# Filler matmuls on the tensor engine in the two-expert turns of the MoE block loop

A Trainium2 kernel in raw Bass, reviewed for correctness before it was run.

## The reference

~~~python
import jax, jax.numpy as jnp
from jax import lax
import numpy as np
D_MODEL = 1024
BATCH = 1
SEQ = 128
DEPTH = 1
DEC_BATCH = 1
DEC_SEQ = 256
PAST_LEN = 128
GRID_W = 64
N_HEADS_A = 8
HEAD_DIM_A = 64
D_ATT = N_HEADS_A * HEAD_DIM_A
KH_MAX = 8
KW = 16
Q_BLOCK = 128
D_RNN = 512
N_RG_BLOCKS = 8
RG_BLOCK = D_RNN // N_RG_BLOCKS
CONV_W = 4
CONV_PAD = (2, 1)
RG_C = 8.0
N_EXPERTS = 64
TOP_K = 8
N_GROUPS = 8
TOPK_GROUP = 4
D_EXPERT = 256
D_SHARED = 256
ROUTED_SCALE = 2.5
N_MOD = 6
EPS = 1e-6
NEG = -1e30
D_IN = 3 * D_ATT + 2 * D_RNN + 2 * D_MODEL
SPLITS = (D_ATT, 2 * D_ATT, 3 * D_ATT, 3 * D_ATT + D_RNN, 3 * D_ATT + 2 * D_RNN, 3 * D_ATT + 2 * D_RNN + D_MODEL)
kernel_name = "hybrid_natten_rglru_moe_diffusion_step"
def rmsnorm(x, g):
    xf = x.astype(jnp.float32)
    y = xf * lax.rsqrt(jnp.mean(xf * xf, axis=-1, keepdims=True) + EPS)
    return (y * g.astype(jnp.float32)).astype(x.dtype)
def adaln(cvec, w, b):
    m = jax.nn.silu(cvec) @ w + b
    return m.reshape(cvec.shape[0], N_MOD, D_MODEL)
def modulate(h, m, i):
    return h * (1.0 + m[:, i + 1][:, None, :]) + m[:, i][:, None, :]
def dwconv(x, w, b):
    y = lax.conv_general_dilated(x, w[:, None, :], window_strides=(1,), padding=[CONV_PAD],
                                 dimension_numbers=('NWC', 'WIO', 'NWC'), feature_group_count=D_RNN)
    return y + b
def _lin_combine(e1, e2):
    a1, b1 = e1
    a2, b2 = e2
    return a1 * a2, a2 * b1 + b2
def rglru(xc, wa, ba, wx, bx, lam, h0, reverse):
    B, T, _ = xc.shape
    xb = xc.reshape(B, T, N_RG_BLOCKS, RG_BLOCK)
    r = jax.nn.sigmoid((jnp.einsum('btnd,nde->btne', xb, wa).reshape(B, T, D_RNN) + ba).astype(jnp.float32))
    i = jax.nn.sigmoid((jnp.einsum('btnd,nde->btne', xb, wx).reshape(B, T, D_RNN) + bx).astype(jnp.float32))
    log_a = -RG_C * r * jax.nn.softplus(-lam.astype(jnp.float32))
    a = jnp.exp(log_a)
    u = jnp.sqrt(jnp.maximum(1.0 - jnp.exp(2.0 * log_a), 0.0)) * (i * xc.astype(jnp.float32))
    if reverse:
        a, u = jnp.flip(a, 1), jnp.flip(u, 1)
    a_cum, u_cum = lax.associative_scan(_lin_combine, (a, u), axis=1)
    h = a_cum * h0.astype(jnp.float32)[:, None, :] + u_cum
    h_last = h[:, -1]
    if reverse:
        h = jnp.flip(h, 1)
    return h.astype(xc.dtype), h_last.astype(xc.dtype)
def rg_branch(xr, yg, conv_w, conv_b, rg_wa, rg_ba, rg_wx, rg_bx, rg_lam, h0_f, h0_b):
    xc = dwconv(xr, conv_w, conv_b)
    hf, hf_last = rglru(xc, rg_wa[0], rg_ba[0], rg_wx[0], rg_bx[0], rg_lam[0], h0_f, False)
    hb, hb_last = rglru(xc, rg_wa[1], rg_ba[1], rg_wx[1], rg_bx[1], rg_lam[1], h0_b, True)
    return (hf + hb) * jax.nn.gelu(yg), hf_last, hb_last
def merge(o_a, o_b, ga, gb, w_pa, w_pb, w_out):
    return (jax.nn.sigmoid(ga) * (o_a @ w_pa) + jax.nn.sigmoid(gb) * (o_b @ w_pb)) @ w_out
def ctx_attention(q, k, v):
    B, S, H, dh = q.shape
    nb = S // Q_BLOCK
    qb = q.reshape(B, nb, Q_BLOCK, H, dh).transpose(1, 0, 2, 3, 4)
    scale = HEAD_DIM_A ** -0.5
    def block(qi):
        s = jnp.einsum('bqhd,bshd->bhqs', qi, k).astype(jnp.float32) * scale
        p = jax.nn.softmax(s, axis=-1).astype(v.dtype)
        return jnp.einsum('bhqs,bshd->bqhd', p, v)
    o = lax.map(block, qb)
    return o.transpose(1, 0, 2, 3, 4).reshape(B, S, H * dh)
def na_attention(q, k, v, k_ctx, v_ctx, rpb):
    B, T, H, dh = q.shape
    rows = T // GRID_W
    kh = min(KH_MAX, rows)
    qg = q.reshape(B, rows, GRID_W, H, dh)
    kg = k.reshape(B, rows, GRID_W, H, dh)
    vg = v.reshape(B, rows, GRID_W, H, dh)
    r = jnp.arange(rows)
    row_idx = jnp.clip(r - kh // 2, 0, rows - kh)[:, None] + jnp.arange(kh)[None, :]
    k_rows = kg[:, row_idx]
    v_rows = vg[:, row_idx]
    w = jnp.arange(GRID_W)
    col_start = jnp.clip(w - KW // 2, 0, GRID_W - KW)
    col_in = (w[None, :] >= col_start[:, None]) & (w[None, :] < col_start[:, None] + KW)
    drow = row_idx - r[:, None] + (KH_MAX - 1)
    dcol = jnp.clip(w[None, :] - w[:, None], -(KW - 1), KW - 1) + (KW - 1)
    bias = rpb[:, drow[:, None, :, None], dcol[None, :, None, :]]
    scale = HEAD_DIM_A ** -0.5
    s_loc = jnp.einsum('brwhd,brjkhd->bhrwjk', qg, k_rows).astype(jnp.float32) * scale + bias[None].astype(jnp.float32)
    s_loc = jnp.where(col_in[:, None, :], s_loc, NEG)
    s_ctx = jnp.einsum('brwhd,bshd->bhrws', qg, k_ctx).astype(jnp.float32) * scale
    n_loc = kh * GRID_W
    s = jnp.concatenate([s_loc.reshape(B, H, rows, GRID_W, n_loc), s_ctx], axis=-1)
    p = jax.nn.softmax(s, axis=-1).astype(v.dtype)
    p_loc = p[..., :n_loc].reshape(B, H, rows, GRID_W, kh, GRID_W)
    p_ctx = p[..., n_loc:]
    o = jnp.einsum('bhrwjk,brjkhd->brwhd', p_loc, v_rows) + jnp.einsum('bhrws,bshd->brwhd', p_ctx, v_ctx)
    return o.reshape(B, T, H * dh)
def mixer_context(h, w_in, conv_w, conv_b, rg_wa, rg_ba, rg_wx, rg_bx, rg_lam, w_pa, w_pb, w_out):
    B, S, _ = h.shape
    q, k, v, xr, yg, ga, gb = jnp.split(h @ w_in, SPLITS, axis=-1)
    q = q.reshape(B, S, N_HEADS_A, HEAD_DIM_A)
    k = k.reshape(B, S, N_HEADS_A, HEAD_DIM_A)
    v = v.reshape(B, S, N_HEADS_A, HEAD_DIM_A)
    o_a = ctx_attention(q, k, v)
    h0 = jnp.zeros((B, D_RNN), h.dtype)
    o_b, hf, hb = rg_branch(xr, yg, conv_w, conv_b, rg_wa, rg_ba, rg_wx, rg_bx, rg_lam, h0, h0)
    return merge(o_a, o_b, ga, gb, w_pa, w_pb, w_out), k, v, hf, hb
def mixer_latent(h, k_ctx, v_ctx, h0_f, h0_b, rpb, w_in, conv_w, conv_b, rg_wa, rg_ba, rg_wx, rg_bx, rg_lam, w_pa, w_pb, w_out):
    B, T, _ = h.shape
    q, k, v, xr, yg, ga, gb = jnp.split(h @ w_in, SPLITS, axis=-1)
    q = q.reshape(B, T, N_HEADS_A, HEAD_DIM_A)
    k = k.reshape(B, T, N_HEADS_A, HEAD_DIM_A)
    v = v.reshape(B, T, N_HEADS_A, HEAD_DIM_A)
    o_a = na_attention(q, k, v, k_ctx, v_ctx, rpb)
    o_b, _, _ = rg_branch(xr, yg, conv_w, conv_b, rg_wa, rg_ba, rg_wx, rg_bx, rg_lam, h0_f, h0_b)
    return merge(o_a, o_b, ga, gb, w_pa, w_pb, w_out)
def moe(h, w_router, b_router, w_gate_e, w_up_e, w_down_e, w_gate_s, w_up_s, w_down_s):
    B, T, D = h.shape
    t = h.reshape(B * T, D)
    n = t.shape[0]
    s = jax.nn.sigmoid((t @ w_router).astype(jnp.float32))
    sb = s + b_router.astype(jnp.float32)
    grp = sb.reshape(n, N_GROUPS, N_EXPERTS // N_GROUPS)
    gscore = lax.top_k(grp, 2)[0].sum(-1)
    _, gidx = lax.top_k(gscore, TOPK_GROUP)
    gmask = jax.nn.one_hot(gidx, N_GROUPS, dtype=jnp.float32).sum(1) > 0
    emask = jnp.repeat(gmask, N_EXPERTS // N_GROUPS, axis=1)
    _, idx = lax.top_k(jnp.where(emask, sb, NEG), TOP_K)
    wk = jnp.take_along_axis(s, idx, axis=-1)
    wk = wk / jnp.sum(wk, axis=-1, keepdims=True) * ROUTED_SCALE
    gates = jnp.einsum('nk,nke->ne', wk, jax.nn.one_hot(idx, N_EXPERTS, dtype=jnp.float32)).astype(t.dtype)
    act = jax.nn.silu(jnp.einsum('nd,edf->nef', t, w_gate_e)) * jnp.einsum('nd,edf->nef', t, w_up_e) * gates[:, :, None]
    routed = jnp.einsum('nef,efd->nd', act, w_down_e)
    shared = (jax.nn.silu(t @ w_gate_s) * (t @ w_up_s)) @ w_down_s
    return (routed + shared).reshape(B, T, D)
def setup_inputs(seed: int = 0) -> dict:
    key = jax.random.key(seed)
    ks = jax.random.split(key, 40)
    def nrm(k, shape, scale):
        return jax.random.normal(k, shape, jnp.float32) * scale
    u = jax.random.uniform(ks[20], (DEPTH, 2, D_RNN), jnp.float32, minval=0.9, maxval=0.999)
    a0 = u ** (1.0 / RG_C)
    rg_lam = jnp.log(a0) - jnp.log1p(-a0)
    return {
        "x_prompt": nrm(ks[0], (BATCH, SEQ, D_MODEL), 1.0),
        "x_sample": nrm(ks[1], (DEC_BATCH, DEC_SEQ, D_MODEL), 1.0),
        "cache_k": nrm(ks[2], (DEC_BATCH, DEPTH, PAST_LEN, N_HEADS_A, HEAD_DIM_A), 1.0),
        "cache_v": nrm(ks[3], (DEC_BATCH, DEPTH, PAST_LEN, N_HEADS_A, HEAD_DIM_A), 1.0),
        "state_h_fwd": nrm(ks[4], (DEC_BATCH, DEPTH, D_RNN), 0.5),
        "state_h_bwd": nrm(ks[5], (DEC_BATCH, DEPTH, D_RNN), 0.5),
        "c": nrm(ks[6], (DEC_BATCH, D_MODEL), 1.0),
        "c_ctx": nrm(ks[7], (D_MODEL,), 1.0),
        "norm1_g": 1.0 + nrm(ks[8], (DEPTH, D_MODEL), 0.05),
        "norm2_g": 1.0 + nrm(ks[9], (DEPTH, D_MODEL), 0.05),
        "final_g": 1.0 + nrm(ks[10], (D_MODEL,), 0.05),
        "w_ada": nrm(ks[11], (DEPTH, D_MODEL, N_MOD * D_MODEL), 0.5 * D_MODEL ** -0.5),
        "b_ada": nrm(ks[12], (DEPTH, N_MOD * D_MODEL), 0.02),
        "w_in": nrm(ks[13], (DEPTH, D_MODEL, D_IN), D_MODEL ** -0.5),
        "rpb": nrm(ks[14], (DEPTH, N_HEADS_A, 2 * KH_MAX - 1, 2 * KW - 1), 0.5),
        "conv_w": nrm(ks[15], (DEPTH, CONV_W, D_RNN), CONV_W ** -0.5),
        "conv_b": nrm(ks[16], (DEPTH, D_RNN), 0.02),
        "rg_wa": nrm(ks[17], (DEPTH, 2, N_RG_BLOCKS, RG_BLOCK, RG_BLOCK), RG_BLOCK ** -0.5),
        "rg_ba": nrm(ks[18], (DEPTH, 2, D_RNN), 0.02),
        "rg_wx": nrm(ks[19], (DEPTH, 2, N_RG_BLOCKS, RG_BLOCK, RG_BLOCK), RG_BLOCK ** -0.5),
        "rg_bx": nrm(ks[21], (DEPTH, 2, D_RNN), 0.02),
        "rg_lam": rg_lam,
        "w_pa": nrm(ks[22], (DEPTH, D_ATT, D_MODEL), D_ATT ** -0.5),
        "w_pb": nrm(ks[23], (DEPTH, D_RNN, D_MODEL), D_RNN ** -0.5),
        "w_out": nrm(ks[24], (DEPTH, D_MODEL, D_MODEL), D_MODEL ** -0.5),
        "w_router": nrm(ks[25], (DEPTH, D_MODEL, N_EXPERTS), D_MODEL ** -0.5),
        "b_router": nrm(ks[26], (DEPTH, N_EXPERTS), 0.01),
        "w_gate_e": nrm(ks[27], (DEPTH, N_EXPERTS, D_MODEL, D_EXPERT), D_MODEL ** -0.5),
        "w_up_e": nrm(ks[28], (DEPTH, N_EXPERTS, D_MODEL, D_EXPERT), D_MODEL ** -0.5),
        "w_down_e": nrm(ks[29], (DEPTH, N_EXPERTS, D_EXPERT, D_MODEL), D_EXPERT ** -0.5),
        "w_gate_s": nrm(ks[30], (DEPTH, D_MODEL, D_SHARED), D_MODEL ** -0.5),
        "w_up_s": nrm(ks[31], (DEPTH, D_MODEL, D_SHARED), D_MODEL ** -0.5),
        "w_down_s": nrm(ks[32], (DEPTH, D_SHARED, D_MODEL), D_SHARED ** -0.5),
    }
def reference(x_prompt, x_sample, cache_k, cache_v, state_h_fwd, state_h_bwd, c, c_ctx,
              norm1_g, norm2_g, final_g, w_ada, b_ada, w_in, rpb, conv_w, conv_b,
              rg_wa, rg_ba, rg_wx, rg_bx, rg_lam, w_pa, w_pb, w_out,
              w_router, b_router, w_gate_e, w_up_e, w_down_e, w_gate_s, w_up_s, w_down_s):
    x_ctx = x_prompt
    x_lat = x_sample
    new_k, new_v, new_hf, new_hb = [], [], [], []
    for l in range(DEPTH):
        mix_w = (w_in[l], conv_w[l], conv_b[l], rg_wa[l], rg_ba[l], rg_wx[l], rg_bx[l], rg_lam[l],
                 w_pa[l], w_pb[l], w_out[l])
        moe_w = (w_router[l], b_router[l], w_gate_e[l], w_up_e[l], w_down_e[l],
                 w_gate_s[l], w_up_s[l], w_down_s[l])
        m = adaln(c_ctx[None, :], w_ada[l], b_ada[l])
        h = modulate(rmsnorm(x_ctx, norm1_g[l]), m, 0)
        o, kc, vc, hf, hb = mixer_context(h, *mix_w)
        x_ctx = x_ctx + m[:, 2][:, None, :] * o
        h = modulate(rmsnorm(x_ctx, norm2_g[l]), m, 3)
        x_ctx = x_ctx + m[:, 5][:, None, :] * moe(h, *moe_w)
        new_k.append(kc)
        new_v.append(vc)
        new_hf.append(hf)
        new_hb.append(hb)
        m = adaln(c, w_ada[l], b_ada[l])
        h = modulate(rmsnorm(x_lat, norm1_g[l]), m, 0)
        o = mixer_latent(h, cache_k[:, l], cache_v[:, l], state_h_fwd[:, l], state_h_bwd[:, l], rpb[l], *mix_w)
        x_lat = x_lat + m[:, 2][:, None, :] * o
        h = modulate(rmsnorm(x_lat, norm2_g[l]), m, 3)
        x_lat = x_lat + m[:, 5][:, None, :] * moe(h, *moe_w)
    y_prompt = rmsnorm(x_ctx, final_g)
    y_sample = rmsnorm(x_lat, final_g)
    return (y_prompt, y_sample, jnp.stack(new_k, axis=1), jnp.stack(new_v, axis=1),
            jnp.stack(new_hf, axis=1), jnp.stack(new_hb, axis=1))
_drawn_inputs = setup_inputs
def setup_inputs(seed=0):
    import zlib
    import numpy as np
    out = dict(_drawn_inputs(seed))
    spreads = {}
    factors = {'rpb': 3.898, 'rg_ba': 7.392, 'rg_bx': 6.679, 'cache_k': 4.194, 'cache_v': 3.262}
    for name, (base, spread) in spreads.items():
        noise = np.random.default_rng([zlib.crc32(name.encode()), seed]).standard_normal(out[name].shape)
        drawn = base * np.exp(spread * noise) if base else spread * noise
        out[name] = __import__('jax').numpy.asarray(drawn.astype(out[name].dtype))
    for name, factor in factors.items():
        out[name] = (out[name] * factor).astype(out[name].dtype)
    return out
~~~

## The kernel before

This version passed the check below.

Parts that the change does not touch are left out, as marked.

~~~python
from contextlib import ExitStack
import concourse.bass as bass
from concourse import mybir
F32 = mybir.dt.float32
BF16 = mybir.dt.bfloat16
I32 = mybir.dt.int32
F32R = mybir.dt.float32r
ALU = mybir.AluOpType
ACT = mybir.ActivationFunctionType
AX = mybir.AxisListType.X
P = 128
D = 1024
KD = D // P
NCTX, NLAT = 128, 256
NTOK = NCTX + NLAT
TT = NTOK // P
H, DH = 8, 64
DATT = H * DH
GW = 64
KH, KW = 8, 16
DRNN = 512
CT = DRNN // P
NE, TOPK, NG = 64, 8, 8
GE = NE // NG
FE = 256
EPS = 1e-6
RG_C = 8.0
SCALED = 2.5
BIG = 1e30
CAP = P
HALF = P // 2
ORDER0, ORDER = "HHHHLLLLLL", "HLLHLHLLHL"
NGRP, EPG, BPG = 4, 16, 10
NPASS_BLK = NGRP * BPG
MAXPASS = 4
RING = 4
UN = BPG
NK = 3
NBLK = NPASS_BLK * MAXPASS
NSIDE = 2 * NPASS_BLK
FIXED = 4
HEAVY = 16
EMPTY = 1024
TABLES = 3 + 8
RC = 387
LAT0 = 131
NTAB = NBLK + 4
NVEC = 52
LOWEST = -3.0e38
CH = 256
QW = 32
NQ = P // QW
MODS = (0, 1, 3, 4, 2, 5)
NADA = 4 * len(MODS)
NSTEP = 24
def hybrid_step(nc, x_prompt, x_sample, cache_k, cache_v, state_f, state_b, c, c_ctx,
                norm1_g, norm2_g, final_g, w_ada, b_ada, w_in, rpb, conv_w, conv_b,
                rg_wa, rg_ba, rg_wx, rg_bx, rg_lam, w_pa, w_pb, w_out,
                w_router, b_router, w_gate_e, w_up_e, w_down_e, w_gate_s, w_up_s, w_down_s,
                y_prompt, y_sample, new_k, new_v, new_hf, new_hb):
    ctx = ExitStack()
    with ctx:
        KB = 1024
        arena = ctx.enter_context(nc.sbuf_tensor("arena", [P, 207 * 256 + 160], F32))
        base = 16512
        def at(name, shape, kb, dt=F32):
            return nc.alloc_sbuf_tensor_at(name, shape, dt, offset=int(base + kb * KB))
        def sem(name):
            return ctx.enter_context(nc.semaphore(name))
        bank = [ctx.enter_context(nc.psum_tensor(f"bank{i}", [P, 512], F32)) for i in range(8)]
        x_sb = at("x_sb", [P, TT, D], 0)
        shared_sb = at("shared_sb", [P, TT, D], 12)
        gate_ffn = at("gate_ffn", [P, 2, D], 24)
        final_g_sb = at("final_g_sb", [P, D], 32)
        small = 36.0
        place, limit = [small], [44]
        def little(name, shape, dt=F32, size=4):
            n = 1
            for s in shape[1:]:
                n *= s
            t = at(name, shape, place[0], dt)
            place[0] += ((n * size + 31) // 32 * 32) / KB
            assert place[0] <= limit[0], name
            return t
        ident = little("ident", [P, P])
        cond_raw = little("cond_raw", [P, 2, KD])
        cond_t = little("cond_t", [P, KD, QW])
        pick = little("pick", [P, 2, P])
        fold = little("fold", [P, 2])
        b_t = little("b_t", [P, 6, KD])
        g1_sb = little("g1_sb", [P, KD])
        g2_sb = little("g2_sb", [P, KD])
        mod_t = little("mod_t", [P, 6, KD, 2])
        scale1 = little("scale1", [P, KD, 2])
        scale2 = little("scale2", [P, KD, 2])
        sumsq = little("sumsq", [P, 3, TT])
        minus_half = little("minus_half", [P, TT])
        rstd = little("rstd", [P, 3, TT])
        vec_rows = little("vec_rows", [NVEC, P])
        vec_t = little("vec_t", [P, NVEC])
        half_b = little("half_b", [P, 16])
        neg_lam = little("neg_lam", [P, 8])
        abs_lam = little("abs_lam", [P, 8])
        softplus = little("softplus", [P, 8])
        decay = little("decay", [P, 8])
        decay2 = little("decay2", [P, 8])
        one = little("one", [P, 1])
        quarter = little("quarter", [P, 1])
        h_last = little("h_last", [P, 8])
        h_last_rows = little("h_last_rows", [8, P])
        neg_max = little("neg_max", [P, 2])
        row_sum = little("row_sum", [P, 2])
        row_inv = little("row_inv", [P, 2])
        router_b = little("router_b", [P, NE])
        load_f = little("load_f", [P, 4])
        more_i = little("more_i", [P, 1], I32)
        slot_val = little("slot_val", [P, UN])
        slot_tok = little("slot_tok", [P, UN], I32)
        slot_gate = little("slot_gate", [P, UN])
        EX = 44
        SLOTS, HIGHS = 4, 2
        chunk_raw = ([at(f"chunk_raw{i}", [P, 2048], EX + 8 * i) for i in range(SLOTS)]
                     + [at(f"chunk_raw{SLOTS + i}", [P, 2048], (EX + 96.125, EX + 147.5)[i]) for i in range(2)])
        chunk_lo = [at(f"chunk_lo{i}", [P, 2048], EX + 8 * i, F32R) for i in range(SLOTS)]
        chunk_hi = [at(f"chunk_hi{i}", [P, 2048], EX + 32 + 8 * i, F32R) for i in range(HIGHS)]
        h_t = at("h_t", [P, KD, NTOK], EX + 129.25)
        h_lo = at("h_lo", [P, KD, NTOK], EX + 48, F32R)
        h_hi = at("h_hi", [P, KD, NTOK], 24, F32R)
        merged_lo = at("merged_lo", [P, KD, NTOK], EX + 48, F32R)
        merged_hi = at("merged_hi", [P, KD, NTOK], EX + 84.25, F32R)
        h2_hi = at("h2_hi", [P, KD, NTOK], EX + 84, F32R)
        h2_lo = at("h2_lo", [P, KD, NTOK], EX + 96, F32R)
        merged = at("merged", [P, KD, NTOK], EX + 48)
        h2_t = at("h2_t", [P, KD, NTOK], EX + 48)
        xhat = at("xhat", [P, TT, D], EX + 60)
        bias_sb = at("bias_sb", [P, 6, H, GW], EX + 60)
        q_t = at("q_t", [P, 4, NTOK], EX + 72.125)
# ... lines 138 to 205 left out
        gate_sum = little("gate_sum", [P, TT])
        before = little("before", [P, P], BF16, 2)
        before_f = little("before_f", [P, P])
        ones_b = little("ones_b", [P, P], BF16, 2)
        g_rest = little("g_rest", [P, TT, NSIDE])
        slot_no = little("slot_no", [P, HALF])
# ... lines 212 to 236 left out
        rpb_dram = nc.dram_tensor("rpb_dram", (7 * H, GW * P), F32, kind="Internal").ap()
        h2_dram = nc.dram_tensor("h2_dram", (NTOK, D), F32, kind="Internal").ap()
        y_dram = nc.dram_tensor("y_dram", (2 * NTOK, D), F32, kind="Internal").ap()
# ... lines 240 to 247 left out
        for kind, i in chunks:
            if kind == "ada":
                slot.append((0, 1, 2, 3, 4, 5, 0, 1)[i] if i < 8 else SLOTS + i % 2)
            else:
                slot.append(ring_next % SLOTS)
                ring_next += 1
        before_in_slot = [max((m for m in range(n) if slot[m] == slot[n]), default=None) for n in range(len(chunks))]
        number = {c: n for n, c in enumerate(chunks)}
        project_of = [(j, m) for j in in_order for m in range(TT if j in (4, 5) else 2)]
        through = {j: n + 1 for n, (j, m) in enumerate(project_of)}
        NPROJ, FIRST_G = len(project_of), through[5]
# ... lines 259 to 267 left out
        S = {n: sem(n) for n in """added cond_loaded vec_loaded cache_loaded bias_loaded block_loaded
# ... lines 269 to 297 left out
        def experts_of(order):
            n, blocks = 0, []
            for kind in order:
                blocks.append(tuple(range(n, n + 1 + (kind == "L"))))
                n += len(blocks[-1])
            assert n == EPG
            return blocks
        turns = {True: experts_of(ORDER0), False: experts_of(ORDER)}
        def rows_of(x, order_x):
            return slice(0, P) if len(order_x) == 1 else slice(HALF * order_x.index(x), HALF * order_x.index(x) + HALF)
        def split_high(act, n):
            j = split_no[n]
# ... lines 310 to 325 left out
        def _(sp):
# ... lines 327 to 352 left out
            for t in range(TT):
                src = x_prompt[0] if t == 0 else x_sample[0, (t - 1) * P:t * P, :]
                sp.dma_start(x_sb[:, t, :], src).then_inc(rows_loaded[t], 16)
            for n in range(len(chunks)):
                load_weights(n)
            def load_gu(x, group, e):
# ... lines 359 to 389 left out
            for u in range(FIXED, BPG):
                now = [(x, expert_at(slice(x, x + 1))) for x in turns[True][u]]
                for x, e in now:
                    load_gu(x, None, e)
# ... lines 394 to 397 left out
            with sp.Fori(1, passes * NGRP) as b:
                late = [(x, expert_at(bass.ds(b * EPG + (x - EPG), 1))) for x in turns[False][-1]]
                for u in range(BPG):
                    now = [(x, expert_at(bass.ds(b * EPG + x, 1))) for x in turns[False][u]]
                    for x, e in now:
                        load_gu(x, b, e)
                    for x, e in late:
                        load_dn(x, b - 1 if u == 0 else b, e)
                    late = now
            for x in turns[False][-1]:
                load_dn(x, passes * NGRP - 1, expert_at(bass.ds(passes * NE + (x - EPG), 1)))
            sp.wait_ge(S["added"], passes * (NPASS_BLK * 16) + 16 * TT)
# ... lines 410 to 418 left out
        def _(pool):
# ... lines 420 to 459 left out
            go(pool.affine_select(out=fold[:, :], in_=fold[:, :], compare_op=ALU.not_equal, fill=1.0, base=-2,
                                  pattern=[[0, 2]], channel_multiplier=1))
            pool.tensor_copy(pick[:, :, :], fold[:, :].unsqueeze(2).to_broadcast([P, 2, P])).then_inc(S["pick_made"], 1)
            at_row = 0
            for ap, n in ((conv_w[0], 16), (conv_b, 4), (rg_ba[0], 8), (rg_bx[0], 8), (rg_lam[0], 8),
# ... lines 465 to 467 left out
            pool.wait_ge(S["rpb_loaded"], 7 * 16)
            go(pool.tensor_copy(rpb_rep[:, :, :], rpb_pad[:, :].unsqueeze(1).to_broadcast([7 * H, 8, P])))
            pool.wait_ge(S["blocks_zero"], 1)
            pool.wait_ge(S["scale1_ready"], 1)
# ... lines 472 to 479 left out
            pool.dma_start(rpb_dram.rearrange("r (w c) -> r w c", c=8 * P),
                           rpb_rep[:, :, :].rearrange("r w c -> r (w c)").unsqueeze(1).to_broadcast([7 * H, GW // 8, 8 * P])
                           ).then_inc(S["rpb_stored"], 16)
            for a in range(4, 6):
# ... lines 484 to 488 left out
            pool.wait_ge(S["merge_mm"], 2 * KD)
            pool.memset(ones_b[:, :], 1.0).then_inc(S["tables_made"], 1)
            go(pool.memset(before_f[:, :], 1.0))
            go(pool.affine_select(out=before_f[:, :], in_=before_f[:, :], compare_op=ALU.is_gt, fill=0.0, base=0,
                                  pattern=[[1, P]], channel_multiplier=-1))
            pool.tensor_copy(before[:, :], before_f[:, :]).then_inc(S["tables_made"], 1)
            pool.memset(group_score[:, :, 8:16], LOWEST).then_inc(S["tables_made"], 1)
            rms(1, S["sumsq2"])
            def count(out, pattern, base, channel=0):
                return pool.iota(out, pattern, base=base, channel_multiplier=channel, allow_small_or_imprecise_dtypes=True)
            go(count(key_bias[:, :], [[-1, NE]], NE - 1))
            for x in range(FIXED):
# ... lines 501 to 582 left out
            for t in range(TT):
                pool.dma_start(y_dram[t * P:(t + 1) * P, :], shared_sb[:, t, :]).then_inc(S["added"], 16)
            block_turn(0, True)
            with pool.Fori(1, passes * NGRP) as b:
                block_turn(b, False)
# ... lines 588 to 593 left out
        def _(act):
# ... lines 595 to 724 left out
            for s in range(NSTEP + 2):
                if s < NSTEP:
# ... lines 727 to 737 left out
                    while evacuated < FIRST_G + parts_through(s) // KD:
                        evacuate(evacuated)
                        evacuated += 1
                        i = in_order.index(project_of[evacuated - 1][0])
                        if project_of[evacuated - 1][1] == 1 and i + 2 < len(in_order):
                            split_after(i)
                if s == 2:
# ... lines 745 to 769 left out
            act.wait_ge(S["merge_done"], KD)
            act.dma_start(final_g_sb[:, :], final_g.rearrange("(a n) -> a n", a=1).to_broadcast([P, D])).then_inc(S["late_loaded"], 16)
            act.dma_start(router_b[:, :], b_router[0:1, :].to_broadcast([P, NE])).then_inc(S["late_loaded"], 16)
            act.dma_start(w_router_sb[:, :, :], w_router[0].rearrange("(p k) n -> p k n", k=KD)).then_inc(S["router_loaded"], 16)
            for n in range(number[("out", 2)], number[("out", 3)] + 1):
# ... lines 775 to 824 left out
            def block_turn(b, first):
                for u in range(UN):
                    i = u if first else b * UN + u
                    experts = turns[first][u]
                    act.wait_ge(S["gu_used"], experts[-1] + 1 if first else b * EPG + (experts[-1] + 1))
                    act.activation(silu_sb[:, :], bank[2 + u % 2][:, 0:FE], ACT.Silu).then_inc(S["silu_done"], 1)
# ... lines 831 to 833 left out
            x_copy(0)
            block_turn(0, True)
            with act.Fori(1, passes * NGRP) as b:
                block_turn(b, False)
# ... lines 838 to 844 left out
        def _(pe):
# ... lines 846 to 883 left out
            def spread(i):
                pe.wait_ge(S["pick_made"], 1)
                pe.wait_ge(S["row_biased"], 16 * (i + 1))
                for n in range(4):
                    if 4 * i + n >= 2:
                        pe.wait_ge(S["bc_evac"], 4 * i + n - 1)
                    pe.matmul(bank[(4, 0)[i] + n % 2][:, :], pick[:, n // 2, :], m_row[i][:, 512 * (n % 2):512 * (n % 2) + 512],
                              start=True, stop=True).then_inc(S["bc_mm"], 1)
            for a in range(2):
                for h in range(2):
# ... lines 894 to 932 left out
            for n in range(16):
# ... lines 934 to 936 left out
                pe.matmul(bank[(0, 1, 4, 5)[n % 4]][:, 0:RC], block_w[:, d, kind, t, :], xc[:, t, :],
                          start=True, stop=True).then_inc(S["gates_mm"], 1)
            project(6)
            project(7)
# ... lines 941 to 972 left out
            def scores(s):
# ... lines 974 to 978 left out
                if t == 0:
                    mm = pe.matmul(bank[s % 2][:, 0:NCTX], q, k_t[rows, h // 2, 0:NCTX], start=True, stop=True)
                else:
                    pe.matmul(bank[s % 2][:, 0:NLAT], q, k_t[rows, h // 2, NCTX:NTOK], start=True, stop=True)
                    mm = pe.matmul(bank[s % 2][:, NLAT:384], q, ck_t[rows, h // 2, :], start=True, stop=True)
                mm.then_inc(S["s_mm"], 1)
            def turn(s):
# ... lines 986 to 991 left out
            def values(s):
# ... lines 993 to 999 left out
                for j, v in enumerate(vs):
                    mm = pe.matmul(bank[6 + s % 2][rows, 0:P], v, pt_sb[:, s % 2, j * P:(j + 1) * P],
                                   start=(j == 0), stop=(j == len(vs) - 1))
                mm.then_inc(S["o_mm"], 1)
            def project_parts(lo, hi):
# ... lines 1005 to 1060 left out
            for t in range(TT):
                pe.wait_ge(S["h2_ready"], 2 * t + 2)
                for k in range(KD):
                    mm = pe.matmul(bank[0][:, t * NE:(t + 1) * NE], h2_t[:, k, t * P:(t + 1) * P], w_router_sb[:, k, :],
                                   start=(k == 0), stop=(k == KD - 1))
            mm.then_inc(S["router_mm"], 1)
            pe.wait_ge(S["hl_copied"], 1)
            for n in range(6):
                t, half = divmod(n, 2)
                if n >= 2:
                    pe.wait_ge(S["h2r_evac"], n - 1)
                for j in range(4):
                    mm = pe.transpose(bank[6 + n % 2][:, j * P:(j + 1) * P], h2_t[:, 4 * half + j, t * P:(t + 1) * P], ident[:, :])
                mm.then_inc(S["h2r_mm"], 1)
            pe.wait_ge(S["h2_split"], TT)
            for m in range(4):
                kind, half = divmod(m, 2)
                w = arrived("sgu", kind)
                for k in range(KD):
                    at_m = k * FE + half * P
                    mm = three_products(bank[2 + m][:, 0:NTOK], [a[:, at_m:at_m + P] for a in w],
                                        [a[:, k, :] for a in (h2_hi, h2_lo)], k == 0, k == KD - 1)
                mm.then_inc(S["sh_mm"], 1)
                if m == 1:
                    pe.wait_ge(S["chosen_ready"], 1)
                    pe.wait_ge(S["tables_made"], 3)
                    for t in range(TT + 1):
                        lhs = [ones_b] * min(t, TT) + [before] * (t < TT)
                        for j, table in enumerate(lhs):
                            mm = pe.matmul(bank[1][:, t * NE:(t + 1) * NE], table[:, :], chosen_b[:, j, :],
                                           start=(j == 0), stop=(j == len(lhs) - 1))
                    mm.then_inc(S["rank_mm"], 1)
            pe.wait_ge(S["keys_made"], 2)
            pe.wait_ge(S["score_done"], 1)
            for n in range(2):
                mm = pe.transpose(bank[0][0:NE, n * P:(n + 1) * P], keys[:, n * NE:(n + 1) * NE], ident[:, :])
            mm.then_inc(S["keys_mm"], 1)
            pe.wait_ge(S["h2r_evac"], 6)
            for at_bank, table, made in ((7, gates, "gates_made"), (6, rank_f, "rank_made")):
                pe.wait_ge(S[made], 1)
                for t in range(TT):
                    mm = pe.transpose(bank[at_bank][0:NE, t * P:(t + 1) * P], table[:, t, :], ident[:, :])
                mm.then_inc(S["sides_mm"], 1)
            pe.wait_ge(S["picks_made"], 2)
            pe.wait_ge(S["sides_evac"], 2)
            pe.wait_ge(S["tables_made"], TABLES)
            for n, table in enumerate((rank_et, gate_et)):
                for t in range(TT):
                    pe.matmul(bank[1][:, (n * TT + t) * NSIDE:(n * TT + t + 1) * NSIDE], table[:, t * P:(t + 1) * P], side_pick[:, :],
                              start=True, stop=True)
            pe.matmul(bank[0][0:1, 384:384 + NE], expert_no[:, :], seq_pick[:, :], start=True, stop=True)
            pe.matmul(bank[0][:, 256:256 + NSIDE], key_et[:, P:2 * P], side_pick[:, :],
                      start=True, stop=True).then_inc(S["sorted_mm"], 1)
            def block_rows(i, u):
                pe.wait_ge(S["onehot_ready"], i + 1)
                for t in range(TT):
                    mm = pe.matmul(bank[7][:, 0:8], onehot[u % 2][:, t, :], row_tab[:, bass.ds(i, 1), t, :]
                                   .rearrange("p a c -> p (a c)"), start=(t == 0), stop=(t == TT - 1))
                mm.then_inc(S["idx_mm"], 1)
            pe.wait_ge(S["tables_ready"], 1)
            block_rows(0, 0)
            pe.wait_ge(S["idx_ready"], 2)
            block_rows(1, 1)
            w = arrived("sd", 0)
            pe.wait_ge(S["hs_ready"], 1)
            for n in range(6):
                t, half = divmod(n, 2)
                if n == 0:
                    pe.wait_ge(S["passes_ready"], 1)
                    pe.wait_ge(S["sh_silu"], 1)
                if n >= 2:
                    pe.wait_ge(S["shd_evac"], n - 1)
                for k in range(2):
                    at_k = k * D + 512 * half
                    mm = three_products(bank[2 * (n % 2)][:, :], [a[:, k, t * P:(t + 1) * P] for a in (hs_hi, hs_lo)],
                                        [a[:, at_k:at_k + 512] for a in w], k == 0, k == 1)
                mm.then_inc(S["shd_mm"], 1)
            pe.wait_ge(S["passes_ready"], 1)
            passes = pe.value_load(more_i[0:1, 0:1], min_val=0, max_val=MAXPASS - 1) + 1
            pe.wait_ge(S["shd_evac"], 6)
            pe.wait_ge(S["h2r_evac"], 6)
            def turn_tokens(i, u, first):
                pe.wait_ge(gathered[u % 2], 16 * (u // 2 + 1) if first else (i - u % 2) * 8 + 16)
                for k in range(KD):
                    mm = pe.transpose(bank[k // 4][:, (k % 4) * P:(k % 4 + 1) * P], xg[u % 2][:, k * P:(k + 1) * P], ident[:, :])
                mm.then_inc(S["xgt_mm"], 1)
            def gate_up(u, b, first):
                experts = turns[first][u]
                for x in experts:
                    pe.wait_ge(gu_ready[x % RING], 32 * (x // RING + 1) if first else
                               b * (EPG // RING * 32) + 32 * (x // RING + 1))
                for k in range(KD):
                    for x in experts:
                        at_x = rows_of(x, experts)
                        cols = slice(k * CAP + at_x.start, k * CAP + at_x.stop)
                        wide = gu[x % RING][:, :].rearrange("p (g k n) -> p g k n", g=2, n=FE)
                        mm = pe.matmul(bank[2 + u % 2][at_x, :].rearrange("p (g n) -> p g n", g=2), x_t[:, cols], wide[:, :, k, :],
                                       start=(k == 0), stop=(k == KD - 1))
                        if k == KD - 1:
                            mm.then_inc(S["gu_used"], 1)
            def down(u, b, first):
                experts = turns[first][u]
                for x in experts:
                    pe.wait_ge(dn_ready[x % RING], 16 * (x // RING + 1) if first else
                               b * (EPG // RING * 16) + 16 * (x // RING + 1))
                i = u if first else b * UN + u
                pe.wait_ge(S["a_ready"], i + 1)
                if not (first and u == 0):
                    pe.wait_ge(S["y_ready"], i)
                for half in range(2):
                    for k in range(2):
                        for x in experts:
                            at_x = rows_of(x, experts)
                            cols = slice(k * CAP + at_x.start, k * CAP + at_x.stop)
                            wc = slice(k * D + 512 * half, k * D + 512 * half + 512)
                            mm = pe.matmul(bank[5 + half][at_x, :], a_t[:, cols], dn[x % RING][:, wc], start=(k == 0), stop=(k == 1))
                            if half == 1 and k == 1:
                                mm.then_inc(S["dn_used"], 1)
            def block_turn(b, first):
                for u in range(UN):
                    i = u if first else b * UN + u
                    pe.wait_ge(S["x_first"], i + 1)
                    pe.wait_ge(S["x_second"], i + 1)
                    gate_up(u, b, first)
                    turn_tokens(i + 1, u + 1, first)
                    if u:
                        down(u - 1, b, first)
                    elif not first:
                        down(UN - 1, b - 1, False)
                    pe.wait_ge(S["act_ready"], i + 1)
                    for k in range(2):
                        mm = pe.transpose(bank[4][:, k * P:(k + 1) * P], act_sb[:, k:FE:2], ident[:, :])
                    mm.then_inc(S["at_mm"], 1)
                    pe.wait_ge(S["idx_ready"], 2 * i + 6)
                    block_rows(i + 3, u + 3)
            pe.wait_ge(S["idx_ready"], 4)
            block_rows(2, 2)
            turn_tokens(0, 0, True)
            block_turn(0, True)
            with pe.Fori(1, passes * NGRP) as b:
                block_turn(b, False)
            down(UN - 1, passes * NGRP - 1, False)
        @block.vector
        def _(dve):
            go = link(dve, S["dve_step"])
            CW, CB, BA, BX, LAM, H0 = 0, 16, 20, 28, 36, 44
            def normalise(n, t, dst, signal):
                dve.tensor_scalar(dst[:, t, :], x_sb[:, t, :], rstd[:, n, t:t + 1], None, ALU.mult).then_inc(signal, 1)
            for t in range(TT):
                dve.wait_ge(S["rstd1"], t + 1)
                normalise(0, t, xhat, S["xhat1"])
            def row(a, h):
                dve.wait_ge(S["ada_mm"], 4 * a + 2 * h + 2)
                dve.tensor_copy(m_row[a % 2][:, 512 * h:512 * h + 512], bank[6 + h][:, :]).then_inc(S["ada_row"], 1)
            def mod_sum(a):
                at_mod = mod_t[:, MODS[a], :, :]
                dve.wait_ge(S["m_spread"], a + 1)
                for half in range(2):
                    go(dve.tensor_reduce(at_mod[:, 4 * half:4 * half + 4, :],
                                         bank[6 + half][:, :].rearrange("p (k q c) -> p k c q", k=4, q=NQ)[:, :, 0:2, :], AX, ALU.add))
                dve.tensor_tensor(at_mod, at_mod, b_t[:, MODS[a], :].unsqueeze(2).to_broadcast([P, KD, 2]),
                                  ALU.add).then_inc(S["mod_copied"], 1)
            def scales(dst, i, g):
                go(dve.scalar_tensor_tensor(dst[:, :, :], mod_t[:, i, :, :], 1.0,
                                            g[:, :].unsqueeze(2).to_broadcast([P, KD, 2]), ALU.add, ALU.mult))
            dve.wait_ge(S["cond_loaded"], 80)
            for a in range(2):
                for h in range(2):
                    row(a, h)
                mod_sum(a)
            dve.wait_ge(S["mod_copied"], 2)
            scales(scale1, 1, g1_sb)
            dve.engine_nop().then_inc(S["scale1_ready"], 1)
            dve.wait_ge(S["xt1"], TT)
            for k in range(KD):
                ins = dve.tensor_scalar(h_t[:, k, P:NTOK], bank[2 + k // 2][:, (k % 2) * 2 * P:(k % 2 + 1) * 2 * P],
                                        scale1[:, k, 1:2], mod_t[:, 0, k, 1:2], ALU.mult, ALU.add)
                if k % 4 == 3:
                    ins.then_inc(S["h_made"], 1)
            for half in range(2):
                ks = slice(4 * half, 4 * half + 4)
                dve.wait_ge(S["h_high"], half + 1)
                dve.tensor_tensor(h_lo[:, ks, :], h_t[:, ks, :], h_hi[:, ks, :].bitcast(F32), ALU.subtract).then_inc(S["h_ready"], 1)
            dve.wait_ge(S["vec_mm"], 1)
            dve.tensor_copy(vec_t[:, :], bank[7][:, 0:NVEC]).then_inc(S["vec_copied"], 1)
            dve.wait_ge(S["vec_copied"], 1)
            go(dve.tensor_scalar(neg_lam[:, :], vec_t[:, LAM:LAM + 8], -1.0, None, ALU.mult))
            dve.tensor_tensor(abs_lam[:, :], vec_t[:, LAM:LAM + 8], neg_lam[:, :], ALU.max).then_inc(S["soft_step"], 1)
            go(dve.tensor_scalar(half_b[:, :], vec_t[:, BA:BA + 16], 0.5, None, ALU.mult))
            def low(i):
                split_low(dve, number[("in", in_order[i])])
            def convolve(t):
                dve.wait_ge(S["w_evac"], t + 1)
                go(dve.tensor_scalar(xc[:, t, :], xr_pad[:, t, 0:RC], vec_t[:, CW + t:CW + t + 1],
                                     vec_t[:, CB + t:CB + t + 1], ALU.mult, ALU.add))
                for tap in range(1, 4):
                    j = CW + tap * CT + t
                    go(dve.scalar_tensor_tensor(xc[:, t, :], xr_pad[:, t, tap:tap + RC], vec_t[:, j:j + 1],
                                                xc[:, t, :], ALU.mult, ALU.add))
            low(1)
            low(2)
            dve.wait_ge(S["soft_step"], 3)
            go(dve.scalar_tensor_tensor(softplus[:, :], neg_lam[:, :], 0.0, softplus[:, :], ALU.max, ALU.add))
            go(dve.tensor_scalar(decay2[:, :], softplus[:, :], -RG_C, None, ALU.mult))
            dve.tensor_scalar(decay[:, :], softplus[:, :], -RG_C / 2, None, ALU.mult).then_inc(S["decay_ready"], 1)
            for t in range(CT):
                convolve(t)
            dve.engine_nop().then_inc(S["conv_done"], 1)
            low(3)
            row(2, 0)
            low(4)
            dve.wait_ge(S["gates_tanh"], 16)
            for d in range(2):
                go(dve.scalar_tensor_tensor(gate_i[:, d, :, :], gate_i[:, d, :, :], 1.0, xc[:, :, :], ALU.add, ALU.mult))
            row(2, 1)
            low(5)
            mod_sum(2)
            dve.wait_ge(S["e2_done"], 8)
            dve.tensor_scalar(gate_e[:, :, :, :], gate_e[:, :, :, :], 1.0, None, ALU.min).then_inc(S["e2_capped"], 1)
            row(3, 0)
            low(6)
            row(3, 1)
            low(7)
            dve.wait_ge(S["root_done"], 1)
# ... lines 1285 to 1313 left out
            for s in range(NSTEP + 1):
                if s < NSTEP:
                    h, t = unit(s)
                    b = s % 2
                    if s == H:
                        dve.wait_ge(S["bias_loaded"], 32)
                        dve.wait_ge(S["mask_made"], 2)
                        go(dve.tensor_tensor(bias_sb[:, :, :, :].rearrange("p s h c -> p (s h) c"),
                                             bias_sb[:, :, :, :].rearrange("p s h c -> p (s h) c"),
                                             col_mask[:, :].unsqueeze(1).to_broadcast([P, 6 * H, GW]), ALU.add))
                    dve.wait_ge(S["s_mm"], s + 1)
                    if t == 0:
                        dve.tensor_reduce(neg_max[:, b:b + 1], bank[b][:, 0:NCTX], AX, ALU.max, negate=True).then_inc(S["max_ready"], 1)
                    else:
                        first = 2 if t == 1 else 0
# ... lines 1329 to 1331 left out
                        go(dve.tensor_copy(s_sb[:, b, NLAT:384], bank[b][:, NLAT:384]))
                        dve.tensor_reduce(neg_max[:, b:b + 1], s_sb[:, b, :], AX, ALU.max, negate=True).then_inc(S["max_ready"], 1)
                    n = NCTX if t == 0 else 384
                    dve.wait_ge(S["exp_done"], s + 1)
# ... lines 1336 to 1343 left out
                if s == 3:
                    dve.wait_ge(S["ob_high"], 1)
                    dve.tensor_tensor(ob_lo[:, :, :], ob_t[:, :, :], ob_hi[:, :, :].bitcast(F32), ALU.subtract).then_inc(S["ob_split"], 1)
                while s < NSTEP and split_next < len(in_order) and parts_through(s) // KD >= 2 * (split_next - 11):
                    low(split_next)
                    split_next += 1
# ... lines 1350 to 1401 left out
            dve.wait_ge(S["score_done"], 1)
            go(dve.tensor_tensor(biased[:, :, :], score[:, :, :], router_b[:, :].unsqueeze(1).to_broadcast([P, TT, NE]), ALU.add))
            for t in range(TT):
                for g in range(NG):
# ... lines 1406 to 1417 left out
            by_group = lambda ap: ap.rearrange("p t (g e) -> p (t g) e", e=GE)
            spread = lambda ap: ap.rearrange("p t g -> p (t g)").unsqueeze(2).to_broadcast([P, TT * NG, GE])
            go(dve.tensor_tensor(by_group(masked[:, :, :]), by_group(biased[:, :, :]), spread(group_mask[:, :, :]), ALU.mult))
            go(dve.tensor_tensor(by_group(masked[:, :, :]), by_group(masked[:, :, :]), spread(group_pen[:, :, :]), ALU.add))
# ... lines 1422 to 1451 left out
            table = lambda pas: rank_tab[:, pas * NPASS_BLK:(pas + 1) * NPASS_BLK, :]
            shifts = lambda n: shift[:, n, :].rearrange("p (i h) -> p i h", h=2).unsqueeze(1).to_broadcast([P, TT, NPASS_BLK, 2])
            by_tile = lambda ap: ap.rearrange("p i (t h) -> p t i h", h=2)
            go(dve.tensor_tensor(by_tile(table(0)), by_side(0), shifts(0), ALU.subtract))
# ... lines 1456 to 1470 left out
            def select(i, u):
                dve.tensor_tensor(onehot[u % 2][:, :, :].rearrange("p t (h c) -> p (t h) c", h=2),
                                  slot_no[:, :].unsqueeze(1).to_broadcast([P, 2 * TT, HALF]),
                                  rank_tab[:, bass.ds(i, 1), :].rearrange("p a t -> p (a t)").unsqueeze(2)
                                  .to_broadcast([P, 2 * TT, HALF]), ALU.is_equal).then_inc(S["onehot_ready"], 1)
            def numbers(i, u):
                u = u % UN
# ... lines 1478 to 1498 left out
            more = lambda ap: ap[:, NE:MAXPASS * NE].rearrange("a (r x) -> a r x", x=NE)
            again = lambda ap, n: ap.unsqueeze(1).to_broadcast([1, MAXPASS - 1, n])
            go(dve.tensor_copy(more(seq_expert)[:, :, EPG:NE], again(seq_expert[:, EPG:NE], NE - EPG)))
            for g in range(2):
# ... lines 1503 to 1533 left out
            x_copy(0)
            block_turn(0, True)
            with dve.Fori(1, passes * NGRP) as b:
                block_turn(b, False)
# ... lines 1538 to 1547 left out
_INS = ['x_prompt', 'x_sample', 'cache_k', 'cache_v', 'state_h_fwd', 'state_h_bwd', 'c', 'c_ctx', 'norm1_g', 'norm2_g',
        'final_g', 'w_ada', 'b_ada', 'w_in', 'rpb', 'conv_w', 'conv_b', 'rg_wa', 'rg_ba', 'rg_wx', 'rg_bx', 'rg_lam',
        'w_pa', 'w_pb', 'w_out', 'w_router', 'b_router', 'w_gate_e', 'w_up_e', 'w_down_e', 'w_gate_s', 'w_up_s', 'w_down_s']
_OUTS = [(1, 128, 1024), (1, 256, 1024), (1, 1, 128, 8, 64), (1, 1, 128, 8, 64), (1, 1, 512), (1, 1, 512)]
def kernel(**inputs):
# ... lines 1553 to 1558 left out
    for name in _INS:
        a = _np.ascontiguousarray(inputs[name])
        arrays[f"in_{name}_dram"] = a
        args.append(nc.dram_tensor(f"in_{name}_dram", a.shape, _mybir.dt.from_np(a.dtype), kind="ExternalInput").ap())
    for i, shape in enumerate(_OUTS):
        args.append(nc.dram_tensor(f"out_{i}_dram", shape, _mybir.dt.float32, kind="ExternalOutput").ap())
    hybrid_step(nc, *args)
    r = _run(nc, [arrays], core_ids=[0])
    return tuple(r.results[0][f"out_{i}_dram"] for i in range(len(_OUTS)))
~~~

## The change

The change keeps the tensor engine's clock at full rate through the MoE loop, whose turns leave it waiting on weights and copies. In each turn that serves two experts, a new `keep_busy()` issues `BUSY = 14` matmuls of 384 columns just before `gate_up`. Their operands are the constant bf16 tables `ones_b` and `before`. Their results go to columns 128 to 511 of bank 7, of which the loop uses only the first eight columns, and nothing reads them.

~~~diff
--- before.py
+++ after.py
@@ -33,8 +33,9 @@
 NGRP, EPG, BPG = 4, 16, 10
 NPASS_BLK = NGRP * BPG
 MAXPASS = 4
 RING = 4
+BUSY = 14
 UN = BPG
 NK = 3
 NBLK = NPASS_BLK * MAXPASS
 NSIDE = 2 * NPASS_BLK
@@ -1157,8 +1158,12 @@
                         mm = pe.matmul(bank[2 + u % 2][at_x, :].rearrange("p (g n) -> p g n", g=2), x_t[:, cols], wide[:, :, k, :],
                                        start=(k == 0), stop=(k == KD - 1))
                         if k == KD - 1:
                             mm.then_inc(S["gu_used"], 1)
+            def keep_busy():
+                for _ in range(BUSY):
+                    pe.matmul(bank[7][:, P:4 * P].rearrange("p (j c) -> p j c", j=3), ones_b[:, :],
+                              before[:, :].unsqueeze(1).to_broadcast([P, 3, P]), start=True, stop=True)
             def down(u, b, first):
                 experts = turns[first][u]
                 for x in experts:
                     pe.wait_ge(dn_ready[x % RING], 16 * (x // RING + 1) if first else
@@ -1180,8 +1185,10 @@
                 for u in range(UN):
                     i = u if first else b * UN + u
                     pe.wait_ge(S["x_first"], i + 1)
                     pe.wait_ge(S["x_second"], i + 1)
+                    if len(turns[first][u]) > 1:
+                        keep_busy()
                     gate_up(u, b, first)
                     turn_tokens(i + 1, u + 1, first)
                     if u:
                         down(u - 1, b, first)
~~~

## The check

The check is the build for the chip, then a run in the instruction-level simulator with its race detector on. The run must end, and the outputs must be finite and agree with the reference within bounds. The ways it can end:

A. it passes
B. a data race: two accesses to the same memory (SBUF, PSUM or DRAM) that nothing orders, a PSUM bank conflict among them
C. a semaphore race: a wait that different increments can meet, or an increment or clear that is not ordered with a wait and can change what the wait sees
D. deadlock or hang: instructions wait on each other for ever, whether the build finds the cycle, the simulator stops, or the run times out
E. NaN or inf turns up in an output or on the way
F. wrong values: finite, but they differ from the reference by more than the check allows
G. a read of memory that was never written or still holds another tile's data, or an access out of bounds
H. the build refuses the kernel: no space, an operand or instruction that the hardware rules do not allow, or a check of the builder such as low-precision accumulation
I. the chip stops the program with an error

## The review, before the run

**Which bank is shared.** Inside the loop PE uses banks 0 and 1 for `turn_tokens`, 2 and 3 for `gate_up`, 4 for the `act_sb` transposes, 5 and 6 for `down`, and 7 for `block_rows`. The fillers write `bank[7][:, P:4 * P]`. `block_rows` writes `bank[7][:, 0:8]`, which the vector engine's `numbers` evidently reads (its body is left out) before raising `idx_ready` twice per block. The columns are disjoint, but the bank and all four quadrants are the same. The Trainium skill's PSUM page says a PE write and a VectorE read on one bank and quadrant collide even at different addresses, so ordering is needed per bank.

**What orders filler and reader.** Take the first two-expert turn, u = 4 of `ORDER0`, so i = 4.
- At the end of turn 3 PE waits for `idx_ready` ≥ 2·3+6 = 12, meaning blocks 0 to 5 have been read. It then issues `block_rows(6, 6)`.
- Turn 4 waits for `x_first` ≥ 5 and `x_second` ≥ 5, then runs `keep_busy()`.
- The wait that shows block 6 was read is `pe.wait_ge(S["idx_ready"], 2 * i + 6)`, that is 14. It stands at the end of turn 4, after the fillers.

Before the change nothing touched bank 7 between those two points, so the late wait was sufficient. Now 14 matmuls sit in that gap, and the same holds at every `L` turn of `ORDER`.

**Could the x waits cover it?** Only if DVE runs `numbers(i+2)` before its part of `x_copy(i)`.
- `x_copy(0)` stands before `block_turn`, so `x_copy(i)` belongs to turn i-1. Its input comes from `turn_tokens(i)`, early in PE's turn i-1.
- `block_rows(i+2)` is PE's last act in turn i-1, after `act_ready` and the transposes. Its reader naturally follows the x copy, late in turn i-1 or early in turn i.
- Placing the reader first would make every `gate_up` wait behind it.

The DVE `block_turn` is not shown, so this is the doubtful step. No visible wait closes it.

**Timing.** A filler streams 384 columns, about 160 ns at 2.4 GHz, so 14 take about 2.3 µs. They can start right after `block_rows(i+2)` completes, which is exactly when DVE is released by `idx_mm`. If x is already copied, overlap is likely and does not need an unlucky schedule.

**Accumulation bits.** Each filler has `start=True` and clears the bits of all of bank 7. The `block_rows` group is complete before the fillers and the next group opens with `start=(t == 0)`. PE runs in order, so no partial sum is lost. Clearing bits leaves the data in columns 0 to 7 intact, so values should stay right.

**Earlier users of bank 7.** The gate transposes into it are covered by `pe.wait_ge(S["sides_evac"], 2)`, and the `h2_t` transposes by `h2r_evac` ≥ 6. Safe.

**Operands.** Pool writes `ones_b` and `before` and counts them in `tables_made`, for which PE waits (3, then `TABLES`) long before the loop. Both are `little` tiles next to `slot_no`, which `select` uses in the loop, so reuse of their bytes looks unlikely. The address map is partly left out.

**Shapes and dtypes.** The stationary operand is 128×128 bf16 and the moving operand 3×128 with a zero step. The output is 384 fp32 columns in one bank. The rank matmuls already pair these bf16 tables with `chosen_b`. No build refusal is visible.

**Counts.** The fillers neither raise nor wait on a semaphore. `gu_used`, `xgt_mm`, `at_mm` and `idx_mm` keep their values over every `Fori` trip, so no deadlock is added. The filler results are finite and never read.

**Least trusted place:** `keep_busy()` in `block_turn`, ahead of the `idx_ready` wait for the preceding `block_rows`. Waiting for `idx_ready` ≥ 2·i+6 before the fillers would order the two, provided DVE can reach those increments without this turn's later PE work.

Chances: A 0.24, B 0.67, C 0.01, D 0.01, E 0.01, F 0.02, G 0.02, H 0.02, I 0.00.

Forecast: B

## The result

The version failed with a data race.

~~~text
PsumBankConflict: PSUM bank conflict (core 0): DVE READ(bank7) and the earlier PE WRITE(bank7) both use PSUM bank 7, partitions 0-31, and nothing orders them: the earlier instruction is PE instruction #2054 and engine DVE is only synchronized with PE instructions through #2040. Two engines may not access one 2048-byte PSUM bank within the same 32-partition quadrant at the same time, reads included and whether or not their bytes overlap (here partitions 0-127 on PE and 0-127 on DVE): the bank is one single-ported RAM per partition and the hardware does not arbitrate. On trn2 the NEFF runs to completion and NRT reports TRAINIUM_NC_ERROR_TYPE_PSUM_COLLISION (NRT_EXEC_COMPLETED_WITH_ERR, code 1004), a colliding read can return corrupted data and a colliding Activation or DVE write is mostly dropped; measured for every pairing of a PE write, an Activation read or write and a DVE read or write in one block, clean across quadrants and across banks. Order the two with a semaphore wait, or put them on different banks. (neuron-cc's scheduler fences such pairs, in a pass concourse does not run; Tile serializes the accesses to each PSUM bank.)
Prior Instruction I-5044 :  PE Matmult out=[dt.float32@bank7_set+128:[[512, 128], [1, 384]]] in=[dt.bfloat16@before_188_set:[[128, 128], [0, 3], [1, 128]], dt.bfloat16@ones_b_190_set:[[128, 128], [1, 128]]] start_tensor_calc=True stop_tensor_calc=True tile_size=(128, 128) tile_position=(0, 0) 
Current Instruction I-7207 : DVE TensorReduce wait:S[idx_mm]>=7 out=[dt.float32@slot_val_85_set+6:[[10, 128], [1, 1]]] in=[dt.float32@bank7_set:[[512, 128], [1, 2]]] op=AluOpType.add axis=AxisListType.X  update:S[num_step]++1
~~~

## The repair

A later version passed the same check. Against the failing version:

~~~diff
--- before.py
+++ after.py
@@ -28,19 +28,19 @@
 SCALED = 2.5
 BIG = 1e30
 CAP = P
 HALF = P // 2
 ORDER0, ORDER = "HHHHLLLLLL", "HLLHLHLLHL"
 NGRP, EPG, BPG = 4, 16, 10
 NPASS_BLK = NGRP * BPG
 MAXPASS = 4
 RING = 4
-BUSY = 14
+BUSY = 10
 UN = BPG
 NK = 3
 NBLK = NPASS_BLK * MAXPASS
 NSIDE = 2 * NPASS_BLK
 FIXED = 4
 HEAVY = 16
 EMPTY = 1024
 TABLES = 3 + 8
 RC = 387
@@ -1153,22 +1153,22 @@
                 for k in range(KD):
                     for x in experts:
                         at_x = rows_of(x, experts)
                         cols = slice(k * CAP + at_x.start, k * CAP + at_x.stop)
                         wide = gu[x % RING][:, :].rearrange("p (g k n) -> p g k n", g=2, n=FE)
                         mm = pe.matmul(bank[2 + u % 2][at_x, :].rearrange("p (g n) -> p g n", g=2), x_t[:, cols], wide[:, :, k, :],
                                        start=(k == 0), stop=(k == KD - 1))
                         if k == KD - 1:
                             mm.then_inc(S["gu_used"], 1)
-            def keep_busy():
+            def keep_busy(u):
                 for _ in range(BUSY):
-                    pe.matmul(bank[7][:, P:4 * P].rearrange("p (j c) -> p j c", j=3), ones_b[:, :],
-                              before[:, :].unsqueeze(1).to_broadcast([P, 3, P]), start=True, stop=True)
+                    pe.matmul(bank[2 + u % 2][:, :].rearrange("p (j c) -> p j c", j=4), ones_b[:, :],
+                              before[:, :].unsqueeze(1).to_broadcast([P, 4, P]), start=True, stop=True)
             def down(u, b, first):
                 experts = turns[first][u]
                 for x in experts:
                     pe.wait_ge(dn_ready[x % RING], 16 * (x // RING + 1) if first else
                                b * (EPG // RING * 16) + 16 * (x // RING + 1))
                 i = u if first else b * UN + u
                 pe.wait_ge(S["a_ready"], i + 1)
                 if not (first and u == 0):
                     pe.wait_ge(S["y_ready"], i)
@@ -1181,19 +1181,19 @@
                             mm = pe.matmul(bank[5 + half][at_x, :], a_t[:, cols], dn[x % RING][:, wc], start=(k == 0), stop=(k == 1))
                             if half == 1 and k == 1:
                                 mm.then_inc(S["dn_used"], 1)
             def block_turn(b, first):
                 for u in range(UN):
                     i = u if first else b * UN + u
                     pe.wait_ge(S["x_first"], i + 1)
                     pe.wait_ge(S["x_second"], i + 1)
                     if len(turns[first][u]) > 1:
-                        keep_busy()
+                        keep_busy(u)
                     gate_up(u, b, first)
                     turn_tokens(i + 1, u + 1, first)
                     if u:
                         down(u - 1, b, first)
                     elif not first:
                         down(UN - 1, b - 1, False)
                     pe.wait_ge(S["act_ready"], i + 1)
                     for k in range(2):
                         mm = pe.transpose(bank[4][:, k * P:(k + 1) * P], act_sb[:, k:FE:2], ident[:, :])
~~~

## Which parts matter

Each of these was run through the same check:

- only the part of the repair at lines 37 to 37 (from `BUSY = 14`) of the failing version: failed with a data race, as before
- the repair without its part at lines 37 to 37 (from `BUSY = 14`) of the failing version: passed the check

## Why

**The fault.** The new fillers write `bank[7][:, P:4 * P]`, columns 128 to 511. `block_rows` writes `bank[7][:, 0:8]`, and the vector engine reads that result from the same bank. The columns are disjoint, but the bank and its four quadrants are shared, and no wait separates a filler from that read.

**Counting to the message.** `block_rows` raises `idx_mm` once per call. Calls 0, 1 and 2 precede the turns, and turn i then issues `block_rows(i + 3, u + 3)`. So `wait:S[idx_mm]>=7` is the wait for `block_rows(6, 6)`, the last act of turn 3. The output `slot_val_85_set+6` agrees with block 6.

`ORDER0 = "HHHHLLLLLL"` puts the first two-expert turn at u = 4. Before it, at the end of turn 3, PE waited for `idx_ready` ≥ 2·3+6 = 12. Two increments per block make that blocks 0 to 5.

The next visible wait on `idx_ready` is for 14, at the end of turn 4, and it is the first one that covers block 6. The fillers stand at the head of turn 4, so they run while the read of block 6 may still be pending. They must come from turn 4: turns 0 to 3 have one expert each, and PE cannot enter turn 5 before the 14.

The waits on `x_first` and `x_second` do not help. In the simulated run the filler was the earlier instruction and the DVE read the later one, so PE had passed both waits before that read.

The read waits for `block_rows(6, 6)`, which is earlier in PE order than the fillers, and nothing makes it wait for them. The message says DVE is synchronized with PE only through #2040, and the filler is #2054. The gap of 14 equals `BUSY`, which would fit the last of the 14 fillers. How the tool numbers instructions is not shown.

Before the change nothing on PE touched bank 7 between `block_rows(i + 2)` and the `idx_ready` wait of turn i. For bank 7 that wait only had to protect the next `block_rows`.

**The repair.** The effective part aims the fillers at `bank[2 + u % 2]` and passes `u` to `keep_busy(u)`. This is the bank that `gate_up` writes immediately afterwards in the same turn, so on that bank the fillers need no ordering beyond what `gate_up` already needed. That ordering must stand before the fillers: the `gu_ready` waits inside `gate_up` come after them and concern the weights.
- The bank's previous use was two turns back. PE has since passed `pe.wait_ge(S["act_ready"], i + 1)` of that turn and of the one between. That `act_ready` follows the last read of the bank is in lines left out; the passing run agrees with it.
- `UN` is 10, so the alternation carries over from u = 9 to u = 0.
- `gate_up` opens with `start=(k == 0)`. Its two experts together cover all 128 rows and 512 columns, so the filler values are overwritten.

This removes the conflict rather than hiding it: the fillers no longer touch bank 7 at all.

`BUSY = 10` has nothing to do with the fault. Alone it failed with a data race, as before, and the repair without it passed. The widening to four groups of 128 columns only fills the new bank. It was not run apart from the bank change.

**Not settled.** The bodies of `numbers` and of the vector engine's `block_turn` are left out. Waiting for `idx_ready` ≥ 2·i+6 before fillers in bank 7 would also order the two (not run). Whether DVE could always reach that count without PE's later work in the turn cannot be seen. The run reports one conflict; the two-expert turns of `ORDER` have the same visible structure, but no separate report.

## On a chip

It can do harm on a chip. The Trainium skill's PSUM page reports that a TensorE write and a VectorE read of one bank and quadrant at the same time raise `PSUM_COLLISION` (status 1004) even when the columns are disjoint, and that colliding reads mostly get wrong data, a smaller share of it for a smaller footprint than a whole bank. Here the read feeds `slot_val`; how often the two would overlap in time on a chip is not shown.

## The review in hindsight

The review named the pair, the bank, the turn and the missing order. The deciding step was to look for the first wait that proves block 6 was read: "It stands at the end of turn 4, after the fillers." It treated disjoint columns as no protection, which the tool confirmed.

The one open point was whether `x_first` and `x_second` imply the earlier read. The review argued from the natural order of work and said that the lines were not shown. The run bears it out: the filler came before the read.

One sentence must not be read beyond its subject. Under accumulation bits it says "values should stay right". That is sound for the effect of clearing the `has_written` bits. It does not cover the collision itself, where the PSUM page says a colliding reader mostly gets wrong data.

Its suggested wait on `idx_ready` before the fillers is not run. The shipped repair instead moves the fillers to a bank that PE is already free to write at that point.

## What to carry to other kernels

When adding dummy or warm-up matmuls, choose a PSUM bank that the tensor engine already has the right to write at that very point, such as the bank the next real matmul overwrites, if the waits that free that bank stand before the filler as well. Check too that no accumulation group is open there and that the next group starts afresh over everything that will be read. Unused columns of a bank are not free space: ordering is needed per bank and quadrant, reads included. For every instruction moved or added, find the first wait that proves the other engines' earlier accesses to the bank are done, and check that it stands before the new instruction and not merely somewhere in the same turn. Changing the number of such matmuls does not cure a missing order.
